# A change to a kernel

A Trainium2 kernel in raw Bass. Each change is traced through the code before it is run; then its result is given, and at the end why.

## The inputs

From the reference program:

~~~python
D_MODEL = 1024
BATCH = 1
SEQ = 128
DEPTH = 2
DEC_BATCH = 1
DEC_SEQ = 512
PAST_LEN = 128
GRID_W = 64
BLOCK = 128
ROPE_BASE = 10000.0
EPS = 1e-6
N_Q_HEADS = 8
N_KV_HEADS = 2
HEAD_DIM = 64
ATT_Q = N_Q_HEADS * HEAD_DIM
ATT_KV = N_KV_HEADS * HEAD_DIM
N_RET_HEADS = 4
RET_DK = 128
RET_DV = 128
RET_W = N_RET_HEADS * RET_DK
N_MLP_GROUPS = 4
MLP_W = 512
MLP_GC = MLP_W // N_MLP_GROUPS
N_BRANCH = 3
IN_COLS = ATT_Q + 2 * ATT_KV + 4 * RET_W + 2 * MLP_W + N_BRANCH * D_MODEL
N_MOD = 6
N_EXPERTS = 16
N_EXPERT_GROUPS = 4
EXPERTS_PER_GROUP = N_EXPERTS // N_EXPERT_GROUPS
TOP_K = 2
EXPERT_FF = 512
MOE_BLOCK = 128
kernel_name = 'hybrid_diffusion_prefix_trunk_step'
~~~

The reference program's inputs, by name, type and shape:

~~~text
x_prompt: float32 [1, 128, 1024]
x_sample: float32 [1, 512, 1024]
cache_k: float32 [1, 2, 128, 2, 64]
cache_v: float32 [1, 2, 128, 2, 64]
state_ret_fwd: float32 [1, 2, 4, 128, 128]
state_ret_bwd: float32 [1, 2, 4, 128, 128]
c: float32 [1, 1024]
c_ctx: float32 [1024]
w_mod: float32 [2, 1024, 6144]
b_mod: float32 [2, 6144]
norm1: float32 [2, 1024]
norm2: float32 [2, 1024]
w_in: float32 [2, 1024, 6912]
q_norm: float32 [2, 64]
k_norm: float32 [2, 64]
ret_decay_fwd: float32 [2, 4]
ret_decay_bwd: float32 [2, 4]
ret_gn: float32 [2, 512]
mlp_norm: float32 [2, 512]
w_spatial: float32 [2, 4, 128, 128]
b_spatial: float32 [2, 4, 128]
w_att_o: float32 [2, 512, 1024]
w_ret_o: float32 [2, 512, 1024]
w_mlp_o: float32 [2, 512, 1024]
w_out: float32 [2, 1024, 1024]
w_router: float32 [1024, 16]
b_router: float32 [16]
w_gate: float32 [2, 16, 1024, 512]
w_up: float32 [2, 16, 1024, 512]
w_down: float32 [2, 16, 512, 1024]
~~~

## The kernel

This version passes the check below. Parts that the changes do not touch are left out, as marked.

~~~python
from contextlib import ExitStack
import numpy as np
import concourse.bass as bass
from concourse import mybir
F32 = mybir.dt.float32
U32 = mybir.dt.uint32
F32R = mybir.dt.float32r
ALU = mybir.AluOpType
ACT = mybir.ActivationFunctionType
AX = mybir.AxisListType
P = 128
D = 1024
KD = D // P
LAYERS = 2
NT = 5
NS = 4
PROMPT = NT - 1
T = NT * P
GRID_W = 64
EPS = 1e-6
HQ, HKV, DH = 8, 2, 64
HR = 4
NMOD = 6
# ... lines 24 to 29 left out
PAIRS = NE // 2
OVER_PAIRS = (NBLK - NE) // 2
# ... lines 32 to 37 stand in the diff
STATES = [(0, 0), (0, 1), (0, 2), (1, 3), (1, 2), (1, 1), (0, PROMPT), (1, PROMPT)]
def rope_table(dim):
    rows = NS * P // GRID_W
    r = np.repeat(np.arange(rows, dtype=np.float32), GRID_W)
    c = np.tile(np.arange(GRID_W, dtype=np.float32), rows)
# ... lines 43 to 49 left out
def shape_tables():
    i = np.arange(P, dtype=np.float32)
    row = np.broadcast_to(i, (P, P))
    col = row.T
    persistent = [np.eye(P), (col < row), np.ones((P, P)), rope_table(DH), rope_table(P),
# ... lines 55 to 65 left out
    def __init__(self, sem, per, before=0):
        self.sem, self.per, self.before = sem, per, before
# ... lines 68 to 71 left out
        self.eng, self.sem, self.n = eng, sem, 0
# ... lines 73 to 80 left out
def trunk(nc, I, O):
    with ExitStack() as ctx:
        def sem(name):
            return ctx.enter_context(nc.semaphore(name))
        def signal(name, per, before=0):
            return Signal(sem(name), per, before)
        def sb(name, cols, dt=F32):
            return ctx.enter_context(nc.sbuf_tensor(name, [P, cols], dt))
        mod_dram = nc.dram_tensor("mod_dram", (LAYERS, 2, NMOD, D), F32, kind="Internal").ap()
# ... lines 90 to 92 left out
        base = -(-nc.sbuf_base // 32) * 32
        ring_lo = sb("ring_lo", 4 * SLOT)
        work = sb("work", 17664)
        hT = sb("hT", KD * T)
        branch = sb("branch", 3 * 4 * T)
# ... lines 98 to 108 left out
        ps = ctx.enter_context(nc.psum_tensor("ps", [P, 8, 512], F32))
        def w_(a, n):
            return work[:, a:a + n]
        slot = [ring_lo[:, s * SLOT:(s + 1) * SLOT] for s in range(4)] + [w_(0, SLOT), w_(SLOT, SLOT)]
# ... lines 113 to 117 left out
        before = take(const, P)
        ones = take(const, P)
# ... lines 120 to 150 left out
        scT = take(small, 16)
# ... lines 152 to 155 left out
        attT = branch[:, 0:4 * T].rearrange("p (c t) -> p c t", c=4)
        retT = branch[:, 4 * T:8 * T].rearrange("p (c t) -> p c t", c=4)
        cmT = branch[:, 8 * T:12 * T].rearrange("p (c t) -> p c t", c=4)
        aux = branch[:, 4 * T:8 * T]
# ... lines 160 to 169 left out
        mod_mm = sem("mod_mm")
        mod_ev = sem("mod_ev")
        mod_st = sem("mod_st")
        zeroed = sem("zeroed")
        y_zero = sem("y_zero")
        cond_in = sem("cond_in")
# ... lines 176 to 206 stand in the diff
        xs_out = signal("xs_out", 16)
        v_step = sem("dve_step")
# ... lines 209 to 224 left out
        hr_g = signal("h_joined", 2)
# ... lines 226 to 240 left out
        at_a = signal("attT_ready", NT)
# ... lines 242 to 310 left out
        def w(eng, sig, l, n):
            eng.wait_ge(sig.sem, sig.at(l, n))
        def w_loop(eng, sig, value):
            eng.wait_ge(sig.sem, value)
            eng.sem_inc(waited, 1)
        def full_at(key):
# ... lines 317 to 323 stand in the diff
                 "out0": (w_p, 2 * NT - 1), "out1": (w_p, 2 * NT)}
            for b in range(3):
                z[f"g{b}0"] = (g_p, 8 * b + 4)
                z[f"g{b}1"] = (g_p, 8 * b + 8)
                z[f"o{b}"] = (o3_p, 8 * b + 8)
            sig, n = z[name]
            return sig.sem, sig.at(l, n)
        block = ctx.enter_context(nc.Block())
        @block.sync
        def _(sp):
            def load(s, src, nk, cols):
                sp.dma_start(slot[s][:, 0:nk * cols].rearrange("p (k c) -> p k c", k=nk), src).then_inc(full[s], 16)
            def rows(ap):
                return ap.rearrange("(k p) c -> p k c", p=P)
            def source(key):
                if key[0] == "mod":
                    return rows(I["w_mod"][key[1], :, key[2] * 512:(key[2] + 1) * 512]), KD, 512
                l, name = key
# ... lines 342 to 346 left out
                c0 = {"q": 0, "kv": 512, "qr": C_QR, "kr": C_QR + 512, "vr": C_QR + 1024, "gr": C_QR + 1536,
                      "mu": C_MU, "mv": C_MU + 512}.get(name)
                if c0 is None:
                    c0 = C_GATE + D * int(name[1]) + 512 * int(name[2])
                cols = 256 if name == "kv" else 512
                return rows(I["w_in"][l, :, c0:c0 + cols]), KD, cols
            def expert(l, e, half):
                for i, (nm, nk, cols) in enumerate((("w_gate", KD, FF), ("w_up", KD, FF), ("w_down", 4, D))):
                    src = I[nm][l:l + 1, bass.ds(e, 1)].rearrange("o e (k p) c -> p (o e k) c", p=P)
                    yield 3 * half + i, src, nk, cols
            def read_before(l, n, j, s):
                if s % 3 < 2:
                    w_loop(sp, a_p, a_p.at(l, 2 * (n - 2) + 1 + s % 3) + 4 * j)
                else:
                    w_loop(sp, y_p, y_p.at(l, 2 * (n - 2) + 2) + 4 * j)
            held = [None] * 6
            for key in plan:
                if key[0] != "experts":
# ... lines 365 to 374 stand in the diff
                l = key[1]
                tiles = [tile for half in range(2) for tile in expert(l, half, half)]
                for n in ((4, 5, 0, 1, 3, 2) if l + 1 < LAYERS else (0, 2, 3, 1, 4, 5)):
                    s, src, nk, cols = tiles[n]
                    if s < 4:
                        sp.wait_ge(*last_read(held[s]))
                    elif s == 4:
                        w(sp, h2_p, l, NT)
                        w(sp, h2_out, l, 16 * NT)
                    load(s, src, nk, cols)
                with sp.Fori(1, PAIRS) as j:
# ... lines 386 to 389 left out
                w(sp, y_p, l, 4 * PAIRS)
                n_over = sp.value_load(slots_u[0:1, N_OVER:N_OVER + 1], min_val=0, max_val=9)
                with sp.If(n_over > 0):
# ... lines 393 to 399 left out
                with sp.Else():
                    for s in range(6):
                        sp.sem_inc(full[s], 16 * OVER_PAIRS)
# ... lines 403 to 428 left out
        mixT = w_(8192, KD * T).rearrange("p (k t) -> p k t", k=KD)
# ... lines 430 to 436 left out
        shift2 = [w_(5120, D), branch[:, 5120:6144]]
        gain2 = [w_(6144, D), branch[:, 6144:7168]]
        norm2_row = w_(7168, D)
# ... lines 440 to 446 stand in the diff
        hd = [w_(13312 + 512 * b, 512) for b in range(2)]
        hdT = [w_(14336 + 512 * b, 512) for b in range(2)]
# ... lines 449 to 451 left out
        gate2 = branch[:, 0:2 * D].rearrange("p (s d) -> p s d", s=2)
        zeros = branch[:, 8 * T:8 * T + 512]
        cond_rows = hT[0:16, 0:P]
        at[0] = 8 * T
        (r_sc, r_sel, r_mask, r_oh0, r_oh1, r_oh, r_tmp, r_masked) = (
            take(branch, NT * NE).rearrange("p (t e) -> p t e", t=NT) for _ in range(8))
        r_m1, r_n1, r_m2, r_n2 = (take(branch, NT * NG) for _ in range(4))
        r_gs = take(branch, NT * 8).rearrange("p (t e) -> p t e", t=NT)
        r_top = take(branch, NT * 8).rearrange("p (t e) -> p t e", t=NT)
        r_gi = take(branch, NT * 8).bitcast(U32).rearrange("p (t e) -> p t e", t=NT)
        r_ei = take(branch, NT * 8).bitcast(U32).rearrange("p (t e) -> p t e", t=NT)
        r_gf = take(branch, NT)
        r_ef = [take(branch, NT) for _ in range(2)]
# ... lines 465 to 467 left out
        r_dest = [take(branch, NT) for _ in range(2)]
        r_hi, r_ob, r_sum, r_fl = (take(branch, NT) for _ in range(4))
        r_cnt, r_ov, r_c0, r_c1, r_ex = (take(branch, NE) for _ in range(5))
        r_le = take(branch, OVER * NE).rearrange("p (b e) -> p b e", b=OVER)
        r_eo = take(branch, OVER)
        r_mod = [take(branch, NT) for _ in range(2)]
        assert at[0] <= 12 * T, at[0]
# ... lines 475 to 478 left out
        def bank(b, n=512):
            return ps[:, b, 0:n]
        def two(b):
            return ps[:, b:b + 2, :].rearrange("p b c -> p (b c)")[:, 0:T]
        def halves(b):
            return ps[:, b:b + 2, 0:T // 2]
        def in_halves(a):
# ... lines 486 to 518 stand in the diff
                    pe.wait_ge(full[s], full_at((l, name)))
# ... lines 520 to 530 stand in the diff
                for g in range(4):
                    i = pe.transpose(ps[:, 5, g * P:(g + 1) * P], ws_raw[:, g * P:(g + 1) * P], ident)
                i.then_inc(au_p.sem, 1)
                def turn_in(tt):
# ... lines 535 to 538 left out
                    for k in range(KD):
                        i = pe.transpose(ps[:, 2 * (tt % 2) + k // 4, (k % 4) * P:(k % 4 + 1) * P],
                                         xn[:, tt, k * P:(k + 1) * P], ident)
                    i.then_inc(tr_p.sem, 1)
                def project(g, name, tt, cols):
                    wt = loaded(name)
                    if g >= 4:
                        w(pe, z_a, l, g - 3)
                    for k in range(KD):
                        i = mm(bank(4 + g % 4, cols), h3[:, k, tok(tt)], wt[:, k * cols:(k + 1) * cols], k, KD)
# ... lines 549 to 572 left out
                def turn_qk(tt):
# ... lines 574 to 580 left out
                    pe.transpose(ps[:, 2 + tt % 2, 0:P], src, ident).then_inc(qt_p.sem, 1)
# ... lines 582 to 588 left out
                def score(u):
# ... lines 590 to 594 left out
                    part = slice(half * DH, half * DH + DH)
                    if tt < NS:
                        pe.matmul(bank(b), qT[part, i4, tok(tt)], kT[part, 0:512], start=True, stop=True)
                        i = pe.matmul(bank(b + 1, P), qT[part, i4, tok(tt)], kT[part, 512:640], start=True, stop=True)
                    else:
                        i = pe.matmul(bank(b, P), qT[part, i4, tok(tt)], kT[part, 640:768], start=True, stop=True)
                    i.then_inc(s_p.sem, 1)
                def turn_probs(u):
# ... lines 603 to 605 left out
                    nk = 5 if u // HQ < NS else 1
                    for c in range(nk):
                        out = ps[:, 4, c * P:(c + 1) * P] if c < 4 else ps[:, 5, 0:P]
                        i = pe.transpose(out, prob[u % 2][:, c * P:(c + 1) * P], ident)
                    i.then_inc(pt_p.sem, 1)
                def values(u):
                    tt, h = divmod(u, HQ)
                    kv = 640 + DH * (h // 4)
# ... lines 614 to 619 stand in the diff
                            v = zq[:, PROMPT, kv:kv + DH]
                        elif c < NS:
                            v = zq[:, c, kv:kv + DH]
                        else:
                            v = v_cache[:, kv - 640:kv - 640 + DH]
                        i = mm(ps[:, 6 + tt % 2, h * DH:(h + 1) * DH], probT[u % 2][:, c * P:(c + 1) * P], v, c, nk)
                    i.then_inc(pv_p.sem, 1)
                def turn_att(tt):
                    w(pe, at_v, l, tt + 1)
                    for c in range(4):
                        i = pe.transpose(ps[:, 6 + tt % 2, c * P:(c + 1) * P], zq[:, tt, c * P:(c + 1) * P], ident)
                    i.then_inc(at_p.sem, 1)
                NU = NT * HQ
                w(pe, qt_a, l, NT + 1)
                score(0)
                project_split(2, "vr", NT - 1)
                for u in range(NU):
# ... lines 637 to 641 left out
                    if u >= 1:
# ... lines 643 to 648 stand in the diff
                for n, (_, tt) in enumerate(STATES):
# ... lines 650 to 652 left out
                    for h in range(HR):
                        hs = slice(h * P, (h + 1) * P)
                        i = pe.matmul(ps[:, n % 2, hs], kdec[n % 2][:, hs], zr[:, tt, 2, hs], start=True, stop=True)
                    i.then_inc(kv_p.sem, 1)
                def turn_ret(tt):
# ... lines 658 to 660 left out
                    for c in range(4):
                        i = pe.transpose(ps[:, 7, c * P:(c + 1) * P], o_tmp[:, c * P:(c + 1) * P], ident)
                    i.then_inc(rt_p.sem, 1)
                w(pe, pt_a, l, NU)
                w(pe, at_a, l, NT)
                wt = loaded("gr")
# ... lines 667 to 702 left out
                for s, name in enumerate(("mu", "mv")):
                    wt = loaded(name)
# ... lines 705 to 778 left out
                for tt in range(NT):
                    for half in range(2):
                        q = 2 * tt + half
                        wt = loaded(f"out{half}")
                        if q >= 4:
                            w(pe, x_v, l, q - 3)
                        for k in range(KD):
                            i = mm(bank(q % 4), mixT[:, k, tok(tt)], wt[:, k * 512:(k + 1) * 512], k, KD)
# ... lines 787 to 793 left out
                for tt in range(NT):
# ... lines 795 to 807 stand in the diff
                    for t2 in range(tt):
                        mm(out, ones, r_oh[:, t2, :], t2, tt + 1)
                    mm(out, before, r_oh[:, tt, :], tt, tt + 1)
# ... lines 811 to 823 stand in the diff
                    pe.wait_ge(xb_in[b].sem, xb_in[b].at(l, 16 * ((n - b) // 2 + 1)) + (16 * j if on else 0))
                    if n >= 1:
                        pe.wait_ge(xt_a.sem, xt_a.at(l, n) + (2 * j if on else 0))
                    for c in range(KD):
                        i = pe.transpose(ps[:, c // 4, (c % 4) * P:(c % 4 + 1) * P],
                                         xb[b][:, c * P:(c + 1) * P], ident)
                    i.then_inc(xt_p.sem, 1)
                def pair(j, n0, u0):
                    def got(s):
                        pe.wait_ge(full[s], 16 * j + 16 * (expert_base[l][s] + u0 + 1))
                        return slot[s]
                    def gate(b):
                        pe.wait_ge(xt_a.sem, xt_a.at(l, n0 + b + 1) + 2 * j)
                        pe.wait_ge(y_a.sem, y_a.at(l, 2 * (n0 + b) - 2) + 4 * j)
                        wt = got(3 * b)
                        for k in range(KD):
                            i = mm(bank(2 + b), xbT[b][:, k * P:(k + 1) * P], wt[:, k * 512:(k + 1) * 512], k, KD)
                        i.then_inc(a_p.sem, 1)
                    def up(b):
                        wt = got(3 * b + 1)
# ... lines 844 to 851 left out
                    def down(b):
                        pe.wait_ge(ht_v.sem, ht_v.at(l, n0 + b + 1) + 2 * j)
                        wt = got(3 * b + 2)
# ... lines 855 to 885 left out
        def _(act):
            A = act.activation
            for n, nm in enumerate(("c", "c_ctx")):
                src = I[nm].rearrange("o (k p) -> (o k) p", p=P) if nm == "c" else I[nm].rearrange("(k p) -> k p", p=P)
                act.dma_start(cond_rows[KD * n:KD * n + KD, :], src).then_inc(cond_in, 16)
            act.dma_start(const[:, :], I["persistent"]).then_inc(cond_in, 16)
# ... lines 892 to 895 left out
            A(scT, ps[:, 7, 0:16], ACT.Silu).then_inc(cond_s, 1)
            step = Steps(act, a_step)
            roots = [0]
            def root(l, ap):
# ... lines 900 to 919 stand in the diff
                    c0 = 16 * cond_of(tt)
                    for k in range(4):
                        i = A(h3[:, k, tok(tt)], ps[:, 2 * (tt % 2), k * P:(k + 1) * P], ACT.Identity,
                              bias=modc[:, c0 + k:c0 + k + 1], scale=modc[:, c0 + KD + k:c0 + KD + k + 1])
                    i.then_inc(h_a.sem, 1)
                def take_z(g):
# ... lines 926 to 935 left out
                    A(dst, bank(4 + g % 4, n), ACT.Copy, scale=(float(P) ** -0.5 if retention_k else 1.0)
                      ).then_inc(z_a.sem, 1)
# ... lines 938 to 944 stand in the diff
                    take_z(2 * tt)
# ... lines 946 to 949 left out
                step.do(A(lg, lg, ACT.Exp))
                step.do(A(lg, lg, ACT.Copy, scale=-1.0))
                for f in range(2):
                    for h in range(HR):
                        s_ = lg[:, 4 * f + h:4 * f + h + 1]
                        A(dec_q[:, f, h, :], dist[:, (4 + f) * P:(5 + f) * P], ACT.Exp, scale=s_)
                        A(dec_tmp[:, f, h, :], dist[:, 2 * f * P:(2 * f + 1) * P], ACT.Exp, scale=s_)
                    A(dec_k[:, 4 * f:4 * f + 4], lg[:, 4 * f:4 * f + 4], ACT.Exp, scale=kpos[:, f:f + 1])
                A(dec_chunk, lg, ACT.Exp, scale=float(P)).then_inc(dec_a.sem, 1)
# ... lines 959 to 962 left out
                def take_qk(tt):
# ... lines 964 to 967 left out
                    A(kT[:, k0:k0 + P], bank(2 + tt % 2, P), ACT.Copy).then_inc(qt_a.sem, 1)
# ... lines 969 to 972 left out
                def exp_unit(u):
                    n = 640 if u // HQ < NS else P
                    w(act, mx_v, l, u + 1)
                    A(prob[u % 2][:, 0:n], two(2 * (u % 2))[:, 0:n], ACT.Exp, bias=negmax[:, u:u + 1],
                      accum_out=psums[:, u:u + 1]).then_inc(e_a.sem, 1)
                def take_att(tt):
                    w(act, at_p, l, tt + 1)
                    w(act, hr_g, l, 2)
                    A(attT[:, :, tok(tt)], heads(bank(6 + tt % 2)), ACT.Copy).then_inc(at_a.sem, 1)
                NU = NT * HQ
                exp_unit(0)
                take_z(5 * NT - 1)
                for u in range(NU):
# ... lines 986 to 988 left out
                    n = 640 if u // HQ < NS else P
# ... lines 990 to 995 stand in the diff
                def take_ret(tt):
                    w(act, rt_p, l, tt + 1)
                    A(retT[:, :, tok(tt)], heads(bank(7)), ACT.Copy).then_inc(rt_ev.sem, 1)
                for tt in range(NT):
# ... lines 1000 to 1002 left out
                    A(flat(rkT), bank(3), ACT.Copy).then_inc(rk_a.sem, 1)
# ... lines 1004 to 1006 left out
                    A(sgr, bank(5), ACT.Silu).then_inc(gr_a.sem, 1)
# ... lines 1008 to 1012 left out
                for g in range(2 * NT):
                    w(act, m_p, l, g + 1)
                    A((gu if g < NT else gv)[:, g % NT, :], bank(g % 4), ACT.Gelu_apprx_tanh).then_inc(m_a.sem, 1)
                root(l, st[:, 0:NT])
                act.wait_ge(y_zero, 32)
                for tt in range(NT):
                    w(act, cm_p, l, tt + 1)
                    A(cmT[:, :, tok(tt)], heads(bank(6 + tt % 2)), ACT.Copy).then_inc(cm_a.sem, 1)
                for n in range(24):
# ... lines 1022 to 1024 left out
                    A(in_halves(sg[n % 2]), halves(2 * (n % 2)), ACT.Sigmoid).then_inc(g_a.sem, 1)
                def take_h2(tt):
                    w(act, h2_p, l, tt + 1)
                    A(h2T[:, 0:4, tok(tt)], heads(bank(4 + 2 * (tt % 2))), ACT.Copy).then_inc(h2_a.sem, 1)
                for tt in range(NT):
# ... lines 1030 to 1032 left out
                    A(sq2, xh[:, tt, :], ACT.Square, accum_out=st[:, tt:tt + 1]).then_inc(ssq2.sem, 1)
                    root(l, st[:, tt:tt + 1])
                    if tt >= 1:
                        take_h2(tt - 1)
                take_h2(NT - 1)
# ... lines 1038 to 1045 stand in the diff
                        act.wait_ge(xt_p.sem, xt_p.at(l, n + 1) + 2 * j)
                        A(xbT[b], ps[:, 0:2, :].rearrange("p b c -> p (b c)"), ACT.Copy).then_inc(xt_a.sem, 1)
                    def gate(b):
                        act.wait_ge(a_p.sem, a_p.at(l, 2 * (n0 + b) + 1) + 4 * j)
                        A(sa[b], bank(2 + b), ACT.Silu).then_inc(si_a.sem, 1)
                    def store(b):
                        act.wait_ge(y_out[b].sem, y_out[b].at(l, 16 * (n0 // 2)) + 16 * j)
                        for half in range(2):
                            act.wait_ge(y_p.sem, y_p.at(l, 2 * (n0 + b) + half + 1) + 4 * j)
                            A(yb[b][:, half * 512:half * 512 + 512], bank(2 + b if half else 7),
                              ACT.Copy).then_inc(y_a.sem, 1)
# ... lines 1057 to 1062 left out
                    take_x(0, n0 + 2)
                    store(1)
# ... lines 1065 to 1071 stand in the diff
                for b in range(2):
                    w(act, y_out[b], l, 16 * PAIRS)
# ... lines 1074 to 1084 left out
                def weigh(tt):
                    w(act, y1_in[tt % 2], l, 16 * (tt // 2 + 1))
                    A(y1[tt % 2], y1[tt % 2], ACT.Copy, scale=r_wn[0][:, tt:tt + 1]).then_inc(w0_a.sem, 1)
                weigh(0)
                for tt in range(NT):
# ... lines 1090 to 1097 stand in the diff
                        square_in(tt)
                        root(l + 1, st[:, tt:tt + 1])
        @block.vector
        def _(dve):
# ... lines 1102 to 1118 left out
            for l in range(LAYERS):
# ... lines 1120 to 1128 left out
                def modulate(tt):
                    w(V, tr_p, l, tt + 1)
                    c0 = 16 * cond_of(tt)
                    for k in range(4, KD):
                        i = TS(out=h3[:, k, tok(tt)], in0=ps[:, 2 * (tt % 2) + 1, (k - 4) * P:(k - 3) * P],
# ... lines 1134 to 1145 left out
                    i.then_inc(hs_v.sem, 1)
                def split_z(name):
# ... lines 1148 to 1154 stand in the diff
                    V.tensor_copy(high, slot[s_]).then_inc(zh_v.sem, 1)
                modulate(0)
                modulate(1)
                split_z("qr")
# ... lines 1159 to 1167 left out
                split_z("kr")
# ... lines 1169 to 1267 left out
                def split_gate(n):
                    br, c = divmod(n, KD)
                    name = f"g{br}{c // 4}"
                    V.wait_ge(full[slot_of[l, name]], full_at((l, name)))
# ... lines 1272 to 1431 left out
                w(V, tk_p, l, 1)
                V.tensor_copy(slots_u[:, 0:NTAB], ps[:, 2, 0:NTAB]).then_inc(tk_v.sem, 1)
# ... lines 1434 to 1440 stand in the diff
                        V.wait_ge(a_p.sem, a_p.at(l, 2 * (n0 + b) + 2) + 4 * j)
                        TT(out=hd[b], in0=sa[b], in1=bank(4 + b), op=ALU.mult).then_inc(hd_v.sem, 1)
# ... lines 1443 to 1457 left out
                for tt in range(NT):
# ... lines 1459 to 1465 left out
                    if l + 1 < LAYERS and tt >= 1:
                        norm_in(l + 1, tt - 1)
                if l + 1 < LAYERS:
                    norm_in(l + 1, NT - 1)
                    w(V, cb_v, l, NT)
# ... lines 1471 to 1486 stand in the diff
                G.dma_start(mod_rows[32:40, :], I["norm1"][l].rearrange("(k p) -> k p", p=P)).then_inc(aux_in.sem, 16)
                for out, nm in ((qk_gain[:, 0:DH], "q_norm"), (qk_gain[:, DH:2 * DH], "k_norm"),
                                (ret_gain, "ret_gn"), (mlp_gain, "mlp_norm"), (lg[:, 0:4], "ret_decay_fwd"),
                                (lg[:, 4:8], "ret_decay_bwd")):
                    spread(out, I[nm][l]).then_inc(aux_in.sem, 16)
                G.dma_start(ws_raw.rearrange("p (g j) -> p g j", g=4),
                            I["w_spatial"][l].rearrange("g i j -> i g j")).then_inc(aux_in.sem, 16)
                with nc.allow_non_contiguous_dma(reason="512 numbers, once per layer"):
                    G.dma_start(bs, I["b_spatial"][l].rearrange("g i -> i g")).then_inc(aux_in.sem, 16)
                G.dma_start(kc_raw, I["cache_k"][:, l].rearrange("b t h d -> (b t) (h d)")).then_inc(aux_in.sem, 16)
                G.dma_start(v_cache, I["cache_v"][:, l].rearrange("b t h d -> (b t) (h d)")).then_inc(aux_in.sem, 16)
                for n, nm in enumerate(("state_ret_fwd", "state_ret_bwd")):
                    G.dma_start(heads(s_raw[:, 512 * n:512 * n + 512]),
                                I[nm][:, l].rearrange("b h d e -> d (b h) e")).then_inc(aux_in.sem, 16)
                G.dma_start(dist, I["distances"]).then_inc(aux_in.sem, 16)
            def first_mod_rows(l):
                for cond in range(2):
                    G.dma_start(mod_rows[2 * KD * cond:2 * KD * cond + 2 * KD, :],
# ... lines 1505 to 1521 stand in the diff
                if l == 0:
                    G.wait_ge(xin, 32)
# ... lines 1524 to 1526 left out
                for n, name in enumerate(("qr", "kr", "vr")):
                    s_ = slot_of[l, name]
                    w(G, zh_v, l, n + 1)
                    G.tensor_tensor(out=slot_r[s_], in0=slot[s_], in1=slot_r[high_slot[name]].bitcast(F32),
# ... lines 1531 to 1536 left out
                w(G, z_p, l, 5 * NT)
                for n in range(2):
# ... lines 1539 to 1551 stand in the diff
                w(G, s_p, l, NT * HQ)
# ... lines 1553 to 1565 left out
                for n in range(2):
                    part = slice(n * 4 * T, (n + 1) * 4 * T)
                    G.tensor_tensor(out=h_lo[:, part], in0=hT[:, part], in1=h_hi[:, part].bitcast(F32),
# ... lines 1569 to 1575 stand in the diff
                w(G, g_p, l, 24)
                spread(shift2[0], mod_row_of(0, 3)).then_inc(mod2_in.sem, 16)
                spread(gain2[0], mod_row_of(0, 4)).then_inc(mod2_in.sem, 16)
                spread(norm2_row, I["norm2"][l]).then_inc(mod2_in.sem, 16)
# ... lines 1580 to 1583 left out
                for tt in range(NT):
                    w(G, h2_v, l, tt + 1)
# ... lines 1586 to 1592 stand in the diff
                if l + 1 < LAYERS:
# ... lines 1594 to 1603 left out
                gather(0, slice(0, 1))
# ... lines 1605 to 1612 stand in the diff
                    for b, n in ((1, n0 + 1), (0, n0 + 2)):
# ... lines 1614 to 1631 left out
                    w(G, xb_in[b], l, xb_in[b].per)
# ... lines 1633 to 1640 stand in the diff
                    if tt >= 2:
                        w(G, cb_v, l, tt - 1)
                    for n, (dst, sig) in enumerate(((y1[b], y1_in[b]), (y2[b], y2_in[b]))):
# ... lines 1644 to 1652 stand in the diff
                        G.dma_start(out, xr[:, tt, :]).then_inc(fin_out, 16)
            G.wait_ge(kv_out.sem, LAYERS * kv_out.per)
            G.wait_ge(st_out.sem, LAYERS * st_out.per)
            G.wait_ge(fin_out, 16 * NT)
_INS = ["x_prompt", "x_sample", "cache_k", "cache_v", "state_ret_fwd", "state_ret_bwd", "c", "c_ctx", "w_mod", "b_mod",
# ... lines 1658 to 1660 left out
_OUTS = [("y_prompt", (1, P, D)), ("y_sample", (1, NS * P, D)), ("new_k", (1, LAYERS, P, HKV, DH)),
         ("new_v", (1, LAYERS, P, HKV, DH)), ("new_sf", (1, LAYERS, HR, P, P)), ("new_sb", (1, LAYERS, HR, P, P))]
def kernel(**inputs):
# ... lines 1664 to 1674 left out
    for key, a in arrays.items():
        ins[key[3:-5]] = nc.dram_tensor(key, a.shape, _mybir.dt.from_np(a.dtype), kind="ExternalInput").ap()
# ... lines 1677 to 1681 left out
~~~

## The check

Each version is built for the chip and then run in the instruction-level simulator with its race detector on. The run must end, and the outputs must be finite and agree with the reference within bounds. A version can fail by a data race, a semaphore race, a deadlock, NaN or inf, wrong values, a read of memory that it has not written, or a refusal by the build. The simulator fills memory that was never written with NaN and refuses most reads of bytes that still belong to an earlier tile. The race detector takes semaphore waits and drains, with what follows from them, as order. Queue order serves between TensorE's matmuls and transposes, except in the row-tile case below; on another engine it does not order a compute instruction's write after an earlier compute instruction's read, whatever the distance. It also counts as data races, when nothing orders them, two engines on one PSUM bank and 32-partition quadrant, reads included; two matmuls from different row tiles of one tiling mode into one bank and quadrant; and two Pool instructions in which different Q7 cores both read or both write the same 16 partitions, the cores being counted from each operand's start partition. A wait on an engine's compute instruction covers its earlier compute instructions. Most reads of SBUF or PSUM bytes last written under another tensor's name are refused, padding included.

## Change 1, to the kernel above

~~~diff
--- before.py
+++ after.py
@@ -32,6 +32,7 @@
 SLOT = 4096
 BIG = 1.0e30
 QK_TURNS = ((0,), (1, 2), (3,), (4, 5))
+MOD_TURNS = {2: 1, 4: 2}
 DEST, N_OVER, E_OVER = NTAB, NTAB + 2 * NT, NTAB + 2 * NT + 1
 OVER = 2 * OVER_PAIRS
 BLK_IDX = E_OVER + OVER
@@ -176,31 +177,34 @@
         bias_in = sem("bias_in")
         waited = sem("waited")
         MODT = 2 * NMOD
-        MOD_A = 8
-        mixer = [("q", 0), ("kv", 1), ("qr", 2), ("kr", 0), ("vr", 2), ("gr", 0), ("mu", 1), ("mv", 3),
+        NGRP = MODT // 4
+        mixer = [("q", 0), ("kv", 1), ("qr", 2), ("kr", 0), ("vr", 2), ("mods", 1), ("mods", 2),
+                 ("gr", 0), ("mu", 1), ("mv", 3),
                  ("o0", 2), ("g00", 1), ("g01", 0), ("o1", 3), ("g10", 1), ("g11", 0),
                  ("o2", 2), ("g20", 1), ("g21", 0), ("out0", 3), ("out1", 1)]
         high_slot = {"qr": 3, "kr": 1, "vr": 3}
-        guest = {"mu": "kr", "mv": "vr"}
+        guest = {1: "kr", 3: "vr"}
+        mod_slot = {0: (0, 2, 3, 1), 1: (0, 1, 2, 3), 2: (0, 1, 2, 3)}
         uses, use_of, slot_of, plan, expert_base = [0] * 6, {}, {}, [], {}
         def planned(key, s):
             use_of[key], slot_of[key] = uses[s], s
             uses[s] += 1
             plan.append(key)
-        for t in range(MODT):
-            planned(("mod", 0, t), t % 4)
+        def planned_group(l, g):
+            for j in range(4):
+                planned(("mod", l, 4 * g + j), mod_slot[g][j])
+        planned_group(0, 0)
         for l in range(LAYERS):
             for name, s in mixer:
-                planned((l, name), s)
+                if name == "mods":
+                    planned_group(l, s)
+                else:
+                    planned((l, name), s)
             if l + 1 < LAYERS:
-                for t in range(MOD_A):
-                    planned(("mod", l + 1, t), (0, 2, 3, 1, 0, 1, 3, 2)[t])
+                planned_group(l + 1, 0)
             expert_base[l] = list(uses)
             plan.append(("experts", l))
             uses = [u + PAIRS + OVER_PAIRS for u in uses]
-            if l + 1 < LAYERS:
-                for t in range(MOD_A, MODT):
-                    planned(("mod", l + 1, t), (t - MOD_A) % 4)
         full = [sem(f"slot{s}_full") for s in range(6)]
         aux_in = signal("aux_in", 16 * 14)
         modr_in = signal("mod_rows_in", 32)
@@ -317,7 +321,7 @@
             return 16 * (use_of[key] + 1)
         def last_read(key):
             if key[0] == "mod":
-                return mod_mm, MODT * key[1] + key[2] + 1
+                return mod_mm, NGRP * key[1] + key[2] // 4 + 1
             l, name = key
             z = {"q": (z_p, 2 * NT - 1), "kv": (z_p, 2 * NT), "qr": (z_p, 3 * NT), "kr": (z_p, 4 * NT),
                  "vr": (z_p, 5 * NT), "gr": (gr_p, NT), "mu": (m_p, NT), "mv": (m_p, 2 * NT),
@@ -365,10 +369,8 @@
                     s = slot_of[key]
                     if held[s] is not None:
                         sp.wait_ge(*last_read(held[s]))
-                    if key[0] == "mod" and key[2] == MOD_A and key[1] > 0:
-                        sp.wait_ge(bias_in, 16 * (2 * key[1] + 1))
-                    if key[1] in guest:
-                        sp.wait_ge(*last_read((key[0], guest[key[1]])))
+                    if key[0] == "mod" and key[2] // 4 == 1 and s in guest:
+                        sp.wait_ge(*last_read((key[1], guest[s])))
                     load(s, *source(key))
                     held[s] = key
                     continue
@@ -440,7 +442,12 @@
         h2T = branch[:, 0:KD * T].rearrange("p (k t) -> p k t", k=KD)
         slot_oh = [w_(8192 + NT * P * n, NT * P).rearrange("p (t s) -> p t s", t=NT) for n in range(2)]
         block_oh = [w_(9472 + NT * NTAB * n, NT * NTAB).rearrange("p (t b) -> p t b", t=NT) for n in range(2)]
-        mod_batch = {0: (11264, 0), 1: (13312, 0), 2: (15360, MOD_A)}
+        def mod_area(l, g):
+            if g == 0:
+                c = 11264 if l == 0 else 13312
+                return w_(c, 512), w_(c + 512, 512)
+            c = 8 * T + 512 + 1024 * (g - 1)
+            return branch[:, c:c + 512], branch[:, c + 512:c + 1024]
         xb = [w_(8192 + D * b, D) for b in range(2)]
         xbT = [w_(10240 + D * b, D) for b in range(2)]
         sa = [w_(12288 + 512 * b, 512) for b in range(2)]
@@ -486,33 +493,31 @@
             return a.rearrange("p (s c) -> p s c", s=2)
         def cond_of(tt):
             return 1 if tt == PROMPT else 0
-        def mod_at(batch, t, part):
-            base, first = mod_batch[batch]
-            c = base + (t - first) * 512
-            return work[part, c:c + 512]
         def tok(tt):
             return slice(tt * P, (tt + 1) * P)
         @block.tensor
         def _(pe):
             def mm(out, lhsT, rhs, k, n):
                 return pe.matmul(out, lhsT, rhs, start=(k == 0), stop=(k == n - 1))
-            def mod_tile(batch, l, t):
-                n = l * MODT + t
-                if n >= 2:
-                    pe.wait_ge(mod_ev, n - 1)
-                s = slot_of["mod", l, t]
-                pe.wait_ge(full[s], full_at(("mod", l, t)))
-                out = ps[0:2, 4 + t % 2, :]
+            def mod_group(l, g, b):
+                pe.wait_ge(bias_in, 16 * (NGRP * l + g + 1))
+                for j in range(4):
+                    key = ("mod", l, 4 * g + j)
+                    pe.wait_ge(full[slot_of[key]], full_at(key))
                 for k in range(KD):
-                    pe.matmul(out, scT[:, k:16:KD], slot[s][:, k * 512:(k + 1) * 512], start=(k == 0), stop=False)
-                pe.matmul(out, ones[64:65, 0:2], mod_at(batch, t, slice(64, 65)), start=False,
-                          stop=True).then_inc(mod_mm, 1)
+                    for j in range(4):
+                        wt = slot[slot_of["mod", l, 4 * g + j]]
+                        pe.matmul(ps[32 * j:32 * j + 2, b, :], scT[:, k:16:KD], wt[:, k * 512:(k + 1) * 512],
+                                  start=(k == 0), stop=False)
+                bias = mod_area(l, g)[0]
+                for j in range(4):
+                    i = pe.matmul(ps[32 * j:32 * j + 2, b, :], ones[32 * j:32 * j + 1, 0:2],
+                                  bias[32 * j:32 * j + 1, :], start=False, stop=True)
+                i.then_inc(mod_mm, 1)
             pe.wait_ge(cond_in, 16 * 3)
             pe.transpose(ps[:, 7, 0:16], cond_rows, ident[0:16, 0:16]).then_inc(cond_t, 1)
             pe.wait_ge(cond_s, 1)
-            pe.wait_ge(bias_in, 16)
-            for t in range(MODT):
-                mod_tile(0, 0, t)
+            mod_group(0, 0, 4)
             for l in range(LAYERS):
                 def loaded(name):
                     s = slot_of[l, name]
@@ -520,11 +525,8 @@
                     return slot[s]
                 if l > 0:
                     w(pe, hd_v, l - 1, NB2)
-                    pe.wait_ge(bias_in, 16 * (2 * l + 1))
-                    for t in range(MOD_A, MODT):
-                        mod_tile(2, l, t)
                     w(pe, y_a, l - 1, 2 * NB2)
-                pe.wait_ge(mod_ev, MODT * (l + 1))
+                pe.wait_ge(mod_ev, MODT * l + 4)
                 w(pe, aux_in, l, aux_in.per)
                 w(pe, modr_in, l, 32)
                 pe.transpose(ps[:, 4, 0:40], mod_rows, ident[0:40, 0:40]).then_inc(au_p.sem, 1)
@@ -614,6 +616,8 @@
                     w(pe, pt_a, l, u + 1)
                     if h == 0 and tt >= 2:
                         w(pe, at_a, l, tt - 1)
+                    if h == 0 and tt in MOD_TURNS:
+                        pe.wait_ge(mod_ev, MODT * l + 4 + 4 * MOD_TURNS[tt])
                     nk = 5 if tt < NS else 1
                     for c in range(nk):
                         if tt == PROMPT:
@@ -643,6 +647,10 @@
                         values(u - 1)
                     if u >= 11 and (u - 11) % HQ == 0:
                         turn_att((u - 11) // HQ)
+                    if u % HQ == 6 and u // HQ + 1 in MOD_TURNS:
+                        tt = u // HQ + 1
+                        w(pe, at_a, l, tt - 1)
+                        mod_group(l, MOD_TURNS[tt], 6 + tt % 2)
                 values(NU - 1)
                 turn_att(NT - 1)
                 w(pe, e_a, l, NU)
@@ -795,13 +803,8 @@
                     for k in range(KD):
                         i = mm(ps[:, 0, tt * NE:(tt + 1) * NE], h2T[:, k, tok(tt)], w_rt[:, k * NE:(k + 1) * NE], k, KD)
                 i.then_inc(lo_p.sem, 1)
-                def next_mods(first, last):
-                    if l + 1 < LAYERS:
-                        for t in range(first, last):
-                            mod_tile(1, l + 1, t)
                 if l + 1 < LAYERS:
-                    pe.wait_ge(bias_in, 16 * (2 * l + 2))
-                next_mods(0, 3)
+                    mod_group(l + 1, 0, 4)
                 w(pe, oh_v, l, 1)
                 for tt in range(NT):
                     out = ps[:, 1, tt * NE:(tt + 1) * NE]
@@ -811,13 +814,11 @@
                 for tt in range(NT):
                     i = mm(ps[:, 1, 80:96], ones, r_oh[:, tt, :], tt, NT)
                 i.then_inc(rk_p2.sem, 1)
-                next_mods(3, 6)
                 for n in range(2):
                     w(pe, tab_v, l, n + 1)
                     for tt in range(NT):
                         i = mm(ps[:, 2, 0:NTAB], slot_oh[n][:, tt, :], block_oh[n][:, tt, :], n * NT + tt, 2 * NT)
                 i.then_inc(tk_p.sem, 1)
-                next_mods(6, MOD_A)
                 w(pe, tk_v, l, 1)
                 def turn_x(b, n, j=None):
                     on = 0 if j is None else 1
@@ -900,20 +901,20 @@
                 roots[0] += 1
                 act.wait_ge(ms_v.sem, roots[0])
                 A(ap, ap, ACT.Sqrt).then_inc(rt_a.sem, 1)
-            def take_mod(batch, l, t):
-                act.wait_ge(mod_mm, l * MODT + t + 1)
-                A(mod_at(batch, t, slice(0, 2)), ps[0:2, 4 + t % 2, :], ACT.Copy).then_inc(mod_ev, 1)
+            def take_mods(l, g, b):
+                act.wait_ge(mod_mm, l * NGRP + g + 1)
+                rows = mod_area(l, g)[1]
+                for j in range(4):
+                    A(rows[32 * j:32 * j + 2, :], ps[32 * j:32 * j + 2, b, :], ACT.Copy).then_inc(mod_ev, 1)
             def square_in(tt):
                 A(sq1, xr[:, tt, :], ACT.Square, accum_out=st[:, tt:tt + 1]).then_inc(ssq1.sem, 1)
             act.wait_ge(xin, 32)
             for tt in range(NT):
-                take_mod(0, 0, tt)
                 if tt >= 1:
                     act.wait_ge(ssq1.sem, tt)
                 square_in(tt)
                 root(0, st[:, tt:tt + 1])
-            for t in range(NT, MODT):
-                take_mod(0, 0, t)
+            take_mods(0, 0, 4)
             for l in range(LAYERS):
                 def modulate(tt):
                     w(act, tr_p, l, tt + 1)
@@ -938,7 +939,7 @@
                 w(act, mc_v, l, 2)
                 if l > 0:
                     w(act, cb_v, l - 1, NT)
-                act.wait_ge(mod_st, 32 * (l + 1))
+                act.wait_ge(mod_st, 64 * (NGRP * l + 1))
                 modulate(0)
                 modulate(1)
                 for tt in range(NT):
@@ -990,6 +991,9 @@
                     A(probT[u % 2][:, 0:n], two(4)[:, 0:n], ACT.Copy).then_inc(pt_a.sem, 1)
                     if u >= 12 and (u - 12) % HQ == 0:
                         take_att((u - 12) // HQ)
+                    if u % HQ == 7 and u // HQ + 1 in MOD_TURNS:
+                        tt = u // HQ + 1
+                        take_mods(l, MOD_TURNS[tt], 6 + tt % 2)
                 take_att(NT - 1)
                 A(sf_st[0], s_raw[:, 0:512], ACT.Copy).then_inc(st_a.sem, 1)
                 A(sb_st[NS - 1], s_raw[:, 512:1024], ACT.Copy).then_inc(st_a.sem, 1)
@@ -1038,8 +1042,7 @@
                 w(act, lo_p, l, 1)
                 A(flat(r_sc), bank(0, NT * NE), ACT.Sigmoid).then_inc(sc_a.sem, 1)
                 if l + 1 < LAYERS:
-                    for t in range(MOD_A):
-                        take_mod(1, l + 1, t)
+                    take_mods(l + 1, 0, 4)
                 w(act, tk_v, l, 1)
                 def pair(j, n0):
                     def take_x(b, n):
@@ -1065,7 +1068,7 @@
                 w(act, xt_p, l, 1)
                 A(xbT[0], ps[:, 0:2, :].rearrange("p b c -> p (b c)"), ACT.Copy).then_inc(xt_a.sem, 1)
                 if l + 1 < LAYERS:
-                    act.wait_ge(mod_st, 16 * (2 * l + 3))
+                    act.wait_ge(mod_st, 64 * (NGRP * (l + 1) + 1))
                 with act.Fori(0, PAIRS) as j:
                     pair(j, 0)
                 n_over = act.value_load(slots_u[0:1, N_OVER:N_OVER + 1], min_val=0, max_val=9)
@@ -1090,8 +1093,6 @@
                     if tt + 1 < NT:
                         weigh(tt + 1)
                     if l + 1 < LAYERS:
-                        if tt < MODT - MOD_A:
-                            take_mod(2, l + 1, MOD_A + tt)
                         w(act, cb_v, l, tt + 1)
                         if tt >= 1:
                             w(act, ssq1, l + 1, tt)
@@ -1148,7 +1149,7 @@
                     s_ = slot_of[l, name]
                     V.wait_ge(full[s_], full_at((l, name)))
                     if name == "qr":
-                        V.wait_ge(mod_mm, MODT * (l + 1))
+                        V.wait_ge(mod_mm, NGRP * l + 1)
                     else:
                         w(V, z_p, l, 2 * NT if name == "kr" else 3 * NT)
                     high = slot_r[high_slot[name]]
@@ -1434,7 +1435,7 @@
                 w(V, de_v, l, 1)
                 w(V, tk_v, l, 1)
                 if l + 1 < LAYERS:
-                    V.wait_ge(mod_st, 16 * (2 * l + 3))
+                    V.wait_ge(mod_st, 64 * (NGRP * (l + 1) + 1))
                 def pair(j, n0):
                     for b in range(2):
                         V.wait_ge(si_a.sem, si_a.at(l, n0 + b + 1) + 2 * j)
@@ -1471,16 +1472,17 @@
         @block.gpsimd
         def _(pool):
             G = pool
-            def load_bias(batch, l):
-                base, first = mod_batch[batch]
-                n = (MODT, MOD_A, MODT - MOD_A)[batch] * 512
-                G.dma_start(work[64:65, base:base + n], I["b_mod"][l:l + 1, first * 512:first * 512 + n]
+            def load_bias(l, g):
+                G.dma_start(mod_area(l, g)[0][0:P:32, :],
+                            I["b_mod"][l, 2048 * g:2048 * (g + 1)].rearrange("(j c) -> j c", j=4)
                             ).then_inc(bias_in, 16)
-            def store_mods(batch, l, t0, t1):
-                base, first = mod_batch[batch]
-                G.wait_ge(mod_ev, l * MODT + t1)
-                G.dma_start(mod_dram[l].rearrange("s m d -> s (m d)")[:, t0 * 512:t1 * 512],
-                            work[0:2, base + (t0 - first) * 512:base + (t1 - first) * 512]).then_inc(mod_st, 16)
+            def store_mods(l, g):
+                rows = mod_area(l, g)[1]
+                for j in range(4):
+                    G.wait_ge(mod_ev, l * MODT + 4 * g + j + 1)
+                    c = (4 * g + j) * 512
+                    G.dma_start(mod_dram[l].rearrange("s m d -> s (m d)")[:, c:c + 512],
+                                rows[32 * j:32 * j + 2, :]).then_inc(mod_st, 16)
             def spread(out, ap):
                 return G.dma_start(out, ap.partition_broadcast(P))
             def layer_inputs(l):
@@ -1505,17 +1507,15 @@
                                 mod_dram[l, cond, 0:2, :].rearrange("m (k p) -> (m k) p", p=P)
                                 ).then_inc(modr_in.sem, 16)
             load_bias(0, 0)
-            G.wait_ge(full[1], 16)
             G.dma_start(xr[:, 0:NS, :], I["x_sample"].rearrange("o (t p) d -> p (o t) d", p=P)).then_inc(xin, 16)
             G.dma_start(xr[:, PROMPT, :], I["x_prompt"].rearrange("o p d -> (o p) d")).then_inc(xin, 16)
             G.dma_start(w_rt.rearrange("p (k e) -> p k e", k=KD),
                         I["w_router"].rearrange("(k p) e -> p k e", p=P)).then_inc(const_in, 16)
             G.dma_start(b_rt, I["b_router"].partition_broadcast(P)).then_inc(const_in, 16)
             layer_inputs(0)
-            store_mods(0, 0, 0, 4)
-            G.wait_ge(mod_st, 16)
+            store_mods(0, 0)
+            G.wait_ge(mod_st, 64)
             first_mod_rows(0)
-            store_mods(0, 0, 4, MODT)
             for l in range(LAYERS):
                 def mod_row_of(cond, m):
                     return mod_dram[l, cond, m, :]
@@ -1539,13 +1539,17 @@
                     part = slice(4 * T * n, 4 * T * (n + 1))
                     G.tensor_tensor(out=hT[:, part], in0=h_high[n].bitcast(F32), in1=h_lo[:, part].bitcast(F32),
                                     op=ALU.add).then_inc(hr_g.sem, 1)
+                w(G, hr_g, l, 2)
+                for g in range(1, NGRP):
+                    load_bias(l, g)
                 if l == 0:
-                    w(G, hr_g, l, 2)
                     G.memset(zeros, 0.0).then_inc(zeroed, 1)
                     G.wait_ge(zeroed, 1)
                     for half in range(2):
                         G.dma_start(y_dram[NE * P:NBLK * P, half * 512:half * 512 + 512].rearrange("(b p) d -> p b d", p=P),
                                     zeros.unsqueeze(1).broadcast_to([P, OVER, 512])).then_inc(y_zero, 16)
+                for g in range(1, NGRP):
+                    store_mods(l, g)
                 w(G, rr_v, l, NS)
                 w(G, z_a, l, 5 * NT)
                 w(G, dec_a, l, 1)
@@ -1569,7 +1573,7 @@
                                     op=ALU.subtract
                                     ).then_inc(hl_g.sem, 1)
                 w(G, xs_out, l, 16)
-                G.wait_ge(mod_st, 32 * (l + 1))
+                G.wait_ge(mod_st, 64 * NGRP * (l + 1))
                 w(G, cm_v, l, NT)
                 for cond in range(2):
                     spread(gate1[:, cond, :], mod_row_of(cond, 2)).then_inc(res_in.sem, 16)
@@ -1586,7 +1590,7 @@
                     G.dma_start(h2_dram[tok(tt), :], h2[:, tt, :]).then_inc(h2_out.sem, 16)
                 if l + 1 < LAYERS:
                     w(G, ssq2, l, NT)
-                    load_bias(1, l + 1)
+                    load_bias(l + 1, 0)
                 w(G, lo_p, l, 1)
                 for cond in range(2):
                     spread(gate2[:, cond, :], mod_row_of(cond, 5)).then_inc(g2_in.sem, 16)
@@ -1605,8 +1609,8 @@
                 w(G, idx_g, l, 1)
                 fetch(0)
                 if l + 1 < LAYERS:
-                    store_mods(1, l + 1, 0, MOD_A)
-                    G.wait_ge(mod_st, 16 * (2 * l + 3))
+                    store_mods(l + 1, 0)
+                    G.wait_ge(mod_st, 64 * (NGRP * (l + 1) + 1))
                     first_mod_rows(l + 1)
                 def pair(j, n0):
                     w_loop(G, xt_p, xt_p.at(l, n0 + 1) + 2 * j)
@@ -1633,8 +1637,6 @@
                 w(G, y_p, l, 2 * NB2)
                 for b in range(2):
                     w(G, y_out[b], l, y_out[b].per)
-                if l + 1 < LAYERS:
-                    load_bias(2, l + 1)
                 G.wait_ge(y_zero, 32)
                 for tt in range(NT):
                     b = tt % 2
@@ -1644,9 +1646,7 @@
                         c = DEST + NT * n + tt
                         G.indirect_dma_start(dst, None, y_dram, bass.IndirectOffsetOnAxis(ap=slots_u[:, c:c + 1], axis=0)
                                              ).then_inc(sig.sem, 16)
-                if l + 1 < LAYERS:
-                    store_mods(2, l + 1, MOD_A, MODT)
-                else:
+                if l + 1 == LAYERS:
                     for tt in range(NT):
                         w(G, cb_v, l, tt + 1)
                         out = O["y_sample"][0, tok(tt), :] if tt < NS else O["y_prompt"][0]
~~~

### Trace

1. Hunks in order.
- `MOD_TURNS = {2: 1, 4: 2}`; the `mixer` gains ("mods", 1) and ("mods", 2); `guest` is now keyed by slot, `mod_slot` is new, and the slot plan changes. `last_read` for mods counts groups on `mod_mm` (3 per layer).
- SP: the guest wait moves to group 1.
- `mod_area` places groups 1 and 2 in `branch`, and group 0 in `work` at 11264 or 13312.
- PE: `mod_group` writes rows 32j..32j+1 of one bank. It runs at start (bank 4), before the router ranks (bank 4), and at u = 14 and 30 (bank 6). `values` gets a `mod_ev` wait.
- ACT: `take_mods` makes four copies, each incrementing `mod_ev`. `mod_st` waits are rescaled to 64 per group.
- DVE: the `qr` split waits `NGRP * l + 1`, and its `mod_st` wait is rescaled.
- Pool: `load_bias` and `store_mods` work per group. Groups 1 and 2 move after `hr_g`.

2. Slots. Layer 0 group 0 takes 0, 2, 3, 1, then q 0, kv 1, qr 2, kr 0, vr 2. Group 1 loads slots 0..3. Slot 0 waits for kr (z_p 20), and slot 1 for kv (10) plus guest kr (20). Slot 2 waits for vr (25), and slot 3 for group 0's mod_mm 1 plus guest vr (25). The high parts in slots 1 and 3 are therefore finished. Group 2 waits mod_mm 3l+2 and `gr` waits 3l+3. PE reaches those increments at u = 14 and u = 30, before `wt = loaded("gr")`, and nothing in between needs a later slot load. No cycle shows.

3. Are the matmuls legal? `scT[:, k:16:KD]` is K = 128, M = 2, with output starting at 0, 32, 64 or 96, so it uses column tiles. Four quadrants of one bank hold four groups, and the PSUM page of the Trainium skill makes the zero region bank × written quadrants, so interleaved `start=(k == 0)` clears only its own quadrant. The bias matmul reads partition 32j in both operands and writes quadrant j. The four row tiles meet four different quadrants, so no two row tiles of one mode share a quadrant. N = 512 fp32 fills one bank. Legal.

4. Bank 6. tt = 0 uses it for u = 0..7, `turn_att(0)` runs at u = 11 and `take_att(0)` on ACT at u = 12. At u = 14 PE does `w(pe, at_a, l, 1)`, which covers that read. Values for tt = 1 go to bank 7. ACT reads the group at u = 15. `values(16)` is issued at u = 17 and waits mod_ev 12l+8, all four copies. At u = 30 the wait is at_a 3, given by take_att(2) at u = 28; `values(32)` waits 12l+12. ACT waits for mod_mm only after u = 15, while PE needs only ACT's u = 12 work to get there. Both orders hold.

5. Bank 4. Layer start waits mod_ev 12l+4 before the `mod_rows` transpose. For the next layer's group, ACT copies bank 4 before `xbT[0]`, and PE's `gate` waits `xt_a` before `up` uses bank 4. `hd` at 13312 overlaps that group's area, and DVE waits mod_st 64(3(l+1)+1) first. Covered.

6. Bias arrival for groups 1 and 2. Pool issues
`for g in range(1, NGRP): load_bias(l, g)`
without a wait between, and each ends in `.then_inc(bias_in, 16)`. In layer 0, bias_in is 16 after group 0. Both DMAs are then in flight, taking it from 16 to 48. PE at u = 14 does `pe.wait_ge(bias_in, 16 * (NGRP * l + g + 1))`, that is 32. Can group 2's increments meet it? The DMA page of the Trainium skill says engines finish independently, and that with two DMAs in flight on one semaphore the later one's early completions fill the earlier one's count. Thus 32 may be made of, say, 10 from group 1 and 6 from group 2, with part of `bias` for group 1 not landed. Being on one queue does not make the first 16 of these increments group 1's.

7. Does another wait on PE's path cover it? The next bias wait is 48 at u = 30, after the read at u = 14. The `full` waits belong to SP's loads. The at_a wait comes from ACT. Pool's next instructions, the memset, `zeroed` and `store_mods`, do not wait on bias_in, and `store_mods(l, 1)` itself follows PE's group. Nothing else printed separates the two. In layer 1 the values are 64 to 96 with a wait at 80, the same shape. The old version never had two bias loads open: `load_bias(2, l + 1)` came long after PE had waited for the preceding one. The fault stands.

8. The other shared counter, `mod_st`. Group 0 waits 64 with only its four stores open. `64 * NGRP * (l + 1)` is the full total. Later readers wait for totals with no later stores issued. Sound as counts.

9. Reuse of `branch`. Group 1 rows are columns 5120+512+512 = 6144..6655, and group 2 rows 7168..7679. `cmT` is `branch[:, 8 * T:12 * T]`, 5120..7679, written by ACT after cm_p and `act.wait_ge(y_zero, 32)`. The store DMAs read the rows. Which wait orders those reads before `A(cmT...)`? Pool waits mod_st 192(l+1) only after `xs_out`, followed by `w(G, cm_v, l, NT)`, which is not an input to cm_p. ACT's printed waits after u = 31 include no mod_st. y_zero does not cover the stores, which are issued after its zero-fill DMAs. In the printed lines the write is unordered with the DMA reads: likely a second fault, a data race, met later than u = 14. Unchanged hidden lines could only hold it off through some chain not shown.

10. Remaining places. `bias` rows `[0:P:32]` step partitions in dim 0, with four DRAM rows of 512, which matches. PE reads exactly those rows. ACT writes the two rows per quadrant that the stores read, so no unwritten bytes are read. `zeros` ends at 5632, where group 1 begins, so there is no overlap. Who else uses 5632..7679 during attention is left out.

11. Weighing. The slot plan, banks and evictions hold. The earliest fault is the wait for 32 on `bias_in` at u = 14, which increments from either of two open DMAs can satisfy. The cmT write over the store source, unordered in the printed lines, follows later. The forecast is a semaphore race, with a data race as the alternative if the detector accepts one queue's DMAs as ordered.

Verdict before the run: it fails with a semaphore race (chance of passing: 6 in 100).

### Result

The version failed with a semaphore race.

~~~text
SemaphoreRace: PE (I-1397) waits for semaphore $110 bias_in >= 32, which can be met by Pool (I-11739) (incremented it to 32) and also by Pool (I-11740) (incremented it to 48): on hardware the wait may pass after either.
~~~

## Trying a fix

Step 6 found it: PE's wait for `bias_in` >= 32 is met by I-11739, group 1's load, or I-11740, group 2's. Pool needs a `bias_in` wait between these loads; PE's counts then stand. Step 9's `cmT` overwrite also gets a `mod_st` wait.

~~~diff
--- before.py
+++ after.py
@@ -1020,4 +1020,5 @@
                 root(l, st[:, 0:NT])
                 act.wait_ge(y_zero, 32)
+                act.wait_ge(mod_st, 64 * NGRP * (l + 1))
                 for tt in range(NT):
                     w(act, cm_p, l, tt + 1)
@@ -1543,4 +1544,5 @@
                 for g in range(1, NGRP):
                     load_bias(l, g)
+                    G.wait_ge(bias_in, 16 * (NGRP * l + g + 1))
                 if l == 0:
                     G.memset(zeros, 0.0).then_inc(zeroed, 1)
~~~

Group 2's increment now follows group 1's full count, in both layers, so each PE wait has one meaning. ACT's counts of 192 and 384 include every store reading `branch`, and Pool issues those stores before anything that depends on `cmT`, so no cycle appears. No space changes. The remaining risk is a left-out user of columns 5632 to 7679 during attention, or left-out Pool work that attention needs before u = 31. Chance of passing: 77 in 100.

The patched version passed the check.

The run confirms that the waits clear the report; the patched version was not run on a chip. The `bias_in` wait cures the fault but adds more order than needed: the two loads no longer overlap, and the wait after group 2's guards no later load. Calling the `cmT` overwrite a fault guesses that no left-out line orders it. No run reported it.

## Why change 1 failed

The deciding rule is in the DMA page of the Trainium skill: only the full increment shows that a DMA's data has landed. For a wait for a count, a further increment is safe when it is ordered after the wait, or after the increments that the wait counted. Before the change, PE's wait came between one bias load and the next. A chip would be exposed too: by that page some of the bias bytes could be stale. Wrong numbers on a chip: not run.

The trace in hindsight. Step 6 decided it; step 7 rightly found no other wait in the printed lines.

Step 4 is false in "PE needs only ACT's u = 12 work": before u = 14's group, `values(13)` waits `pt_a` 14, which is ACT's u = 13 work. That still precedes ACT's `mod_mm` wait at u = 15, so there is no deadlock.

Step 9 named "a second fault, a data race" between the group stores and `cmT`. No run reported it, and the patched version adds a wait there, so its pass does not show whether left-out lines already ordered the two. The step rested on the printed lines; the pass settles nothing about a chip.

The patched version also closes, for the checker, the doubts on slots, banks and matmul tiles.

To carry over. When a change issues several DMAs back to back on one counting semaphore, check each wait for less than the full total: it does not show that the earlier DMA has landed unless each later one is ordered after that wait, or after the increments that the wait counts.
